# A change to a kernel

A Trainium2 kernel in raw Bass. Each change is traced through the code before it is run; then its result is given, and at the end why.

## The inputs

From the reference program:

~~~python
D_MODEL = 1024
BATCH = 1
SEQ = 512
DEPTH = 1
DEC_BATCH = 8
DEC_SEQ = 1
PAST_LEN = 2048
PAGE_SIZE = 128
HEAD_DIM = 64
MIX_WIDTH = D_MODEL
ATTN_WIDTH = MIX_WIDTH // 2
RWKV_WIDTH = MIX_WIDTH - ATTN_WIDTH
N_ATTN_HEADS = ATTN_WIDTH // HEAD_DIM
N_RWKV_HEADS = RWKV_WIDTH // HEAD_DIM
DILATED_PATTERNS = ((128, 1), (512, 4), (2048, 16))
MAX_WINDOW = max(w for w, _ in DILATED_PATTERNS)
ATTN_QBLOCK = 128
ROPE_THETA = 10000.0
DECAY_LORA = 64
AAA_LORA = 64
GATE_LORA = 128
RWKV_COLS = 3 * RWKV_WIDTH + DECAY_LORA + AAA_LORA + GATE_LORA
RWKV_SPLITS = (RWKV_WIDTH, 2 * RWKV_WIDTH, 3 * RWKV_WIDTH,
               3 * RWKV_WIDTH + DECAY_LORA, 3 * RWKV_WIDTH + DECAY_LORA + AAA_LORA)
IN_COLS = 3 * ATTN_WIDTH + RWKV_COLS
N_EXPERTS = 32
TOP_K = 4
D_EXPERT = D_MODEL
SWIGLU_ALPHA = 1.702
SWIGLU_LIMIT = 7.0
MOE_BLOCK = 128
NORM_EPS = 1e-6
GN_EPS = 64e-5
kernel_name = 'hymba_rwkv7_dilated_moe_step'
~~~

The reference program's inputs, by name, type and shape:

~~~text
x_prompt: float32 [1, 512, 1024]
x_sample: float32 [8, 1, 1024]
cache_k: float32 [1, 8, 2048, 8, 64]
cache_v: float32 [1, 8, 2048, 8, 64]
state_wkv: float32 [1, 8, 8, 64, 64]
state_shift: float32 [1, 8, 1792]
c_prompt: float32 [1, 1024]
c_sample: float32 [8, 1024]
w_ada: float32 [1, 1024, 6144]
b_ada: float32 [1, 6144]
norm1_g: float32 [1, 1024]
norm2_g: float32 [1, 1024]
w_in: float32 [1, 1024, 3328]
q_norm_g: float32 [1, 64]
k_norm_g: float32 [1, 64]
rwkv_mu: float32 [1, 1792]
rwkv_w0: float32 [1, 512]
rwkv_w2: float32 [1, 64, 512]
rwkv_a0: float32 [1, 512]
rwkv_a2: float32 [1, 64, 512]
rwkv_g2: float32 [1, 128, 512]
rwkv_k_k: float32 [1, 512]
rwkv_k_a: float32 [1, 512]
rwkv_r_k: float32 [1, 8, 64]
rwkv_ln_w: float32 [1, 512]
rwkv_ln_b: float32 [1, 512]
w_out: float32 [1, 1024, 1024]
router_w: float32 [1, 1024, 32]
router_b: float32 [1, 32]
moe_w_gu: float32 [1, 32, 1024, 2048]
moe_b_gu: float32 [1, 32, 2048]
moe_w_down: float32 [1, 32, 1024, 1024]
moe_b_down: float32 [1, 32, 1024]
~~~

## The kernel

This version passes the check below. Parts that the changes do not touch are left out, as marked.

~~~python
from contextlib import ExitStack
import numpy as np
import concourse.bass as bass
from concourse import mybir
F32 = mybir.dt.float32
BF16 = mybir.dt.bfloat16
I32 = mybir.dt.int32
ALU = mybir.AluOpType
ACT = mybir.ActivationFunctionType
AXX = mybir.AxisListType.X
P = 128
D = 1024
KT = D // P
SEQ = 512
NB = 8
NT = SEQ // P
TOK = SEQ + NB
HD = 64
NH = 8
AW = NH * HD
RC = 3 * AW + 256
RF = RC // P
PAST = 2048
EXPERTS = 32
TOPK = 4
# ... lines 26 to 30 left out
NSLOT = 6
# ... lines 32 to 35 left out
        self.whole, self.at = whole, 0
    def take(self, *dims, rows=P):
        n = int(np.prod(dims))
        v = self.whole[0:rows, self.at:self.at + n]
        self.at += n
        assert self.at <= self.whole.shape[1], self.at
        if len(dims) == 2:
            v = v.rearrange("p (a b) -> p a b", b=dims[1])
        if len(dims) == 3:
            v = v.rearrange("p (a b c) -> p a b c", b=dims[1], c=dims[2])
        return v
# ... lines 47 to 56 left out
def modulation(nc, io, m):
    NC = NB + 1
    SLAB = 6 * D
    SLABS = NSLOT * SLOT // SLAB
    COLS, GROUPS = 4, SLAB // 512 // 4
    with ExitStack() as ctx:
# ... lines 63 to 67 left out
        bias = a.take(GROUPS, 512)
# ... lines 69 to 71 left out
        a.at = m.scratch_at + (NT + 1) * D
# ... lines 73 to 97 left out
        def _(sp):
# ... lines 99 to 117 left out
        def _(act):
            act.dma_start(m.ident[:, :], io["ident"]).then_inc(consts_in, 16)
            act.wait_ge(cleared, 2)
            for j in range(COLS):
                src = io["b_ada"].rearrange("r (g j n) -> r j g n", j=COLS, n=512)[:, j]
                act.dma_start(bias[32 * j:32 * j + NC], src.broadcast_to([NC, GROUPS, 512])).then_inc(bias_in, 16)
            for i, (part, j0) in enumerate((("norm1_g", 2), ("norm2_g", 0))):
                for n in range(2):
                    rows = slice(32 * (j0 + n), 32 * (j0 + n) + NC)
                    act.dma_start(gains[rows, i, :], io[part][:, n * 512:(n + 1) * 512].broadcast_to([NC, 512])).then_inc(bias_in, 16)
            act.dma_start(levels, io["levels"]).then_inc(levels_in, 16)
            act.wait_ge(c_in, 32)
            nc.scalar.activation(c_sig, c_rows, ACT.Sigmoid).then_inc(sig_done, 1)
# ... lines 131 to 140 left out
        def _(pool):
            nc.gpsimd.memset(bias, 0.0).then_inc(cleared, 1)
# ... lines 143 to 146 left out
        def _(dve):
# ... lines 148 to 154 left out
            nc.vector.tensor_scalar(rstd, ss, 1.0 / D, NORM_EPS, ALU.mult, ALU.add).then_inc(mean_done, 1)
# ... lines 156 to 159 left out
            nc.vector.tensor_add(mod, m.psum[:, 0:GROUPS * 512].rearrange("p (g n) -> p g n", g=GROUPS), bias).then_inc(added, 1)
# ... lines 161 to 166 left out
        def _(pe):
# ... lines 168 to 183 left out
def projection(nc, io, m):
    with ExitStack() as ctx:
        sem = m.sem
        a = Arena(m.arena)
        a.at = m.scratch_at
        a.at += (NT + 1) * D
        h = m.h
        a.at = m.scratch_at
        qk = a.take(2, NT, AW)
        tmp = a.take(2, AW)
        a.at = m.rwkv_at
# ... lines 195 to 204 left out
        tables_in = sem("tables_in")
# ... lines 206 to 213 left out
        own = sem("vector_own")
# ... lines 215 to 225 left out
        def _(sp):
# ... lines 227 to 234 left out
            for t in range(NT + 1):
                r = rows_of(t)
                sp.wait_ge(roped, NT + 1 + t + 1)
                dst = io["k_prompt"][0, 0, t * P:(t + 1) * P] if t < NT else io["k_new"][0, :, 0]
                sp.dma_start(dst.rearrange("t h d -> t (h d)"), qk_of(1, t)[0:r, :]).then_inc(out_k, 16)
            for t in range(NT + 1):
                r = rows_of(t)
                sp.wait_ge(proj_copied, 2 * (NT + 1) + t + 1)
                dst = io["v_prompt"][0, 0, t * P:(t + 1) * P] if t < NT else io["v_new"][0, :, 0]
                sp.dma_start(dst.rearrange("t h d -> t (h d)"), qk_of(2, t)[0:r, :]).then_inc(m.out_v, 16)
            sp.wait_ge(out_k, 16 * (NT + 1))
        @block.scalar
        def _(act):
            act.dma_start(gain[:, 0, :], io["q_norm_g"].broadcast_to([P, HD])).then_inc(tables_in, 16)
            act.dma_start(gain[:, 1, :], io["k_norm_g"].broadcast_to([P, HD])).then_inc(tables_in, 16)
            act.dma_start(cos, io["cos"]).then_inc(tables_in, 16)
            act.dma_start(sin, io["sin"]).then_inc(tables_in, 16)
            for t in range(NT + 1):
                r = rows_of(t)
                act.wait_ge(ht_psum, t + 1)
                for half in range(2):
                    src = m.bank[(2 * t + half) % 4][:, 0:4 * r].rearrange("p (k c) -> p k c", k=4)
                    nc.scalar.copy(m.ht[:, 4 * half:4 * half + 4, cols_of(t)], src).then_inc(ht_copied, 1)
            for u, (n, t) in enumerate(units):
                r = rows_of(t)
                act.wait_ge(proj_mm, u + 1)
                nc.scalar.copy(qk_of(n, t)[0:r, :], m.bank[4 + u % 4][0:r, :]).then_inc(proj_copied, 1)
# ... lines 262 to 270 left out
        def _(dve):
            dve.wait_ge(rows_in, 64)
            for t in range(NT + 1):
                r = rows_of(t)
                rows = row_p if t < NT else row_s
                nc.vector.scalar_tensor_tensor(h[0:r, t, :], h[0:r, t, :], rstd[0:r, t:t + 1], rows[0:r, 1, :],
                                               ALU.mult, ALU.mult).then_inc(h_scaled, 1)
                dve.wait_ge(h_scaled, t + 1)
                nc.vector.tensor_add(h[0:r, t, :], h[0:r, t, :], rows[0:r, 0, :]).then_inc(h_done, 1)
            dve.wait_ge(tables_in, 64)
            done = 0
            def head_sums(u):
# ... lines 283 to 287 left out
                if u:
                    dve.wait_ge(own, done)
                    dve.wait_ge(roped, u)
                nc.vector.tensor_mul(tmp[0:r, 0, :], x, x).then_inc(own, 1)
                dve.wait_ge(own, done + 1)
                nc.vector.tensor_reduce(hs[0:r, u % 2, :], tmp[0:r, 0, :].rearrange("p (h d) -> p h d", d=HD),
                                        AXX, ALU.add).then_inc(own, 1)
                dve.wait_ge(own, done + 2)
                nc.vector.tensor_scalar(hs[0:r, u % 2, :], hs[0:r, u % 2, :], 1.0 / HD, NORM_EPS, ALU.mult,
                                        ALU.add).then_inc(own, 1)
                dve.wait_ge(own, done + 3)
                nc.vector.reciprocal(rn[0:r, u % 2, :], hs[0:r, u % 2, :]).then_inc(head_ms, 1)
                done += 3
            def rotate(u):
# ... lines 302 to 306 left out
                halves = x.rearrange("p (h s d) -> p h s d", h=NH, s=2)
# ... lines 308 to 310 left out
                nc.vector.tensor_mul(heads, heads, rn[0:r, u % 2, :].unsqueeze(2).broadcast_to([r, NH, HD])).then_inc(own, 1)
                dve.wait_ge(own, done + 1)
                nc.vector.tensor_mul(heads, heads, gain[0:r, n, :].unsqueeze(1).broadcast_to([r, NH, HD])).then_inc(own, 1)
                dve.wait_ge(own, done + 2)
                nc.vector.tensor_mul(c, halves, wide_of(cos)).then_inc(own, 1)
                nc.vector.tensor_mul(s, halves, wide_of(sin)).then_inc(own, 1)
                dve.wait_ge(own, done + 4)
                nc.vector.tensor_sub(halves[:, :, 0, :], c[:, :, 0, :], s[:, :, 1, :]).then_inc(own, 1)
                nc.vector.tensor_add(halves[:, :, 1, :], c[:, :, 1, :], s[:, :, 0, :]).then_inc(roped, 1)
# ... lines 320 to 324 left out
        def _(pe):
# ... lines 326 to 355 left out
def attention(nc, io, m):
    SCALE = 1.0 / 8.0
    G = 4
    assert HD == 64
    with ExitStack() as ctx:
        sem = m.sem
        w = Arena(m.wring)
        w.at = SLOT // 2
        vg = w.take(2 * 2, G, AW)
        kg = vg[:, 2:4]
        bias = w.take(SEQ)
# ... lines 367 to 369 left out
        a.at = m.scratch_at
# ... lines 371 to 387 left out
        tables_in = sem("tables_in")
# ... lines 389 to 425 left out
        GROUPS = 2 * RF
# ... lines 427 to 432 left out
        def _(sp):
            sp.dma_start(bias, io["attn_bias"]).then_inc(tables_in, 16)
            sp.dma_start(sbias, io["sample_bias"]).then_inc(tables_in, 16)
            sp.dma_start(own_mask, io["own_mask"]).then_inc(tables_in, 16)
            sp.wait_ge(pad_set, 1)
            def cache_rows(cache, new, dst, b, landed):
                past = cache[0, b].rearrange("t h d -> t (h d)")
                for g, (win, d) in enumerate(PATTERNS):
                    sp.dma_start(dst[:, g, :], past[PAST - win:PAST:d, :]).then_inc(landed, 16)
                sp.dma_start(dst[0:1, 3, :], new[b:b + 1, :]).then_inc(landed, 16)
# ... lines 443 to 462 left out
        def _(pool):
# ... lines 464 to 468 left out
        def _(act):
            def rwkv_columns(n):
                f, x = divmod(n, 2)
                act.wait_ge(rwkv_mm, n + 1)
                at = 1 + x * TOK // 2
                nc.scalar.copy(m.pp[:, f, at:at + TOK // 2], m.bank[2][:, 0:TOK // 2]).then_inc(rwkv_copied, 1)
            for s in range(U + 2):
                if s < U:
# ... lines 477 to 479 left out
                    nc.scalar.activation(prob[:, s % 3, 0:wid], prob[:, s % 3, 0:wid], ACT.Exp, bias=ntop[:, s:s + 1],
                                         scale=SCALE, accum_out=psum_of_p[:, s:s + 1]).then_inc(exp_done, 1)
                if s >= 2:
# ... lines 483 to 487 left out
                    nc.scalar.copy(prob_t[:, u % 2, 0:wid], m.bank[3 + u % 2][:, 0:wid]).then_inc(pt_copied, 1)
                if s < GROUPS:
                    rwkv_columns(s)
                if s == 3 * NB + 6:
                    act.wait_ge(centred, 1)
                    nc.scalar.activation(sc, sc, ACT.Exp, scale=SCALE).then_inc(sample_exp, 1)
# ... lines 494 to 496 left out
        def _(dve):
            nc.vector.memset(ones, 1.0).then_inc(pick_set, 1)
            nc.vector.tensor_copy(pick, m.ident[0:NB, 0:NB].unsqueeze(2).broadcast_to([NB, NB, P])).then_inc(pick_set, 1)
            nc.vector.memset(m.pp[:, :, 0:1], 0.0).then_inc(edge_set, 1)
            dve.wait_ge(tables_in, 48)
# ... lines 502 to 522 left out
            def sample_normalise():
                dve.wait_ge(sums_mm, 1)
                nc.vector.tensor_reduce(rsum.rearrange("p (b h) -> p b h", b=NB),
                                        m.bank[7][:, 0:NB * G * NH].rearrange("p (b g h) -> p b h g", b=NB, g=G),
                                        AXX, ALU.add).then_inc(summed, 1)
# ... lines 528 to 532 left out
            for s in range(U + 3):
# ... lines 534 to 543 left out
                if s < U:
# ... lines 545 to 548 left out
                    nc.vector.tensor_tensor_reduce(prob[:, s % 3, 0:wid], m.bank[s % 2][:, 0:wid], bias[:, SEQ - wid:SEQ],
                                                   1.0, -3.0e38, ALU.add, ALU.max, top[:, s:s + 1]).then_inc(top_done, 1)
                    dve.wait_ge(top_done, s + 1)
                    nc.vector.tensor_scalar(ntop[:, s:s + 1], top[:, s:s + 1], -SCALE, None, ALU.mult).then_inc(max_ready, 1)
                if 1 <= s <= U:
# ... lines 554 to 558 left out
                    nc.vector.tensor_scalar(prob[:, u % 3, 0:wid], prob[:, u % 3, 0:wid], rinv[:, u:u + 1], None,
                                            ALU.mult).then_inc(p_normed, 1)
# ... lines 561 to 575 left out
        def _(pe):
            def rwkv_columns(n):
# ... lines 578 to 582 left out
                cols = slot_view(m.wring, j, 512 if j < NSLOT else 256)
# ... lines 584 to 587 left out
            for s in range(U + 3):
# ... lines 589 to 601 left out
                if s < U:
# ... lines 603 to 605 left out
                    rows = slice(base(h), base(h) + HD)
                    nc.tensor.matmul(m.bank[s % 2][:, 0:(i + 1) * P], m.qt[rows, h // 2, i * P:(i + 1) * P],
                                     m.kt[rows, h // 2, 0:(i + 1) * P], start=True, stop=True).then_inc(scores_mm, 1)
# ... lines 609 to 649 left out
PAIRS = 4
UNITS = 4
REACH_AFTER = (1, 4)
LEVELS = 6
DECAY = float(np.exp(-0.5))
MU, W0, A0, KK_, KA, RK, LNW, LNB = 0, 14, 18, 22, 26, 30, 34, 38
N_PAR = 42
def rwkv(nc, io, m):
    with ExitStack() as ctx:
        sem = m.sem
        w = Arena(m.wring)
# ... lines 661 to 667 stand in the diff
        tri_at = w.at
        tri = w.take(3 * CHUNK)
        ident_c = w.take(CHUNK)
        head_pick = w.take(PAIRS, NH)
        w.at = 0
        lm, x_inv, x_inv_t = (w.take(NH, NT * CHUNK).rearrange("p u (t c) -> p u t c", t=NT) for _ in range(3))
        w.at = 0
        carry = w.take(PAIRS, SEQ).rearrange("p h (c k) -> p h c k", k=CHUNK)
        states = w.take(SEQ // CHUNK - 1, PAIRS * HD).rearrange("p c (h d) -> p c h d", h=PAIRS)
        state_rows = w.take(AW, rows=HD)
        w.at = 3 * PAIRS * TOK + PAIRS * NT * 2 * P
        fresh = w.take(PAIRS, SEQ).rearrange("p h (c d) -> p h c d", d=HD)
        reach = w.take(PAIRS, SEQ)
        w.at = 3 * PAIRS * TOK
        ys = w.take(PAIRS, TOK)
        y_sq = w.take(PAIRS, TOK)
        a = Arena(m.arena)
        a.at = m.rwkv_at
        g = a.take(PAIRS, TOK)
        r = a.take(PAIRS, TOK)
        nn_at = a.at
        k = a.take(PAIRS, TOK)
# ... lines 690 to 700 stand in the diff
        a.at = m.pp_at
        sx = a.take(6, AW, rows=NB)
        a.at = m.pp_at
        zmv = a.take(UNITS, 2 * NT * CHUNK).rearrange("p i (x t c) -> p i x t c", x=2, t=NT)
        s_st = a.take(32, HD)
        s_tmp = a.take(32, HD)
        head_rows = a.take(AW, rows=NH)
        inv = a.take(TOK, rows=NH)
        y_rows = m.small.take(AW, rows=NB)
        par = m.small.take(N_PAR)
        ka1 = m.small.take(PAIRS)
        sh = m.small.take(RF, NB)
        sh_rows = tmp_a.rearrange("p h t -> p (h t)")[0:NB, 0:RC]
        pend = m.small.take(PAIRS, SEQ // CHUNK)
        sp_in = m.small.take(5, HD)
# ... lines 716 to 723 stand in the diff
                 "score_mm lm_copied score_masked x_base xt_base x0_done z_mm z_copied xz_mm x_new xt_new uw_mm uw_copied "
                 "inner_mm fill_mm carry_read fresh_read reach_read chain_mm state_new y_mm y_copied state_psum state_rows_done wkv_out "
                 "mean_mm centred squared var_mm var_ready root_done inv_spread own normed scaled").split()
        q = {n: sem("rw_" + n) for n in names}
        cols = (slice(0, SEQ), slice(SEQ, TOK))
        block = ctx.enter_context(nc.Block())
        def half(s):
            return slice(HD * s, HD * s + HD)
        def score_bank(k):
            return m.bank[4 + k % 4]
        def by_parity(view, par):
            return view.rearrange("p h (t x c) -> p h t x c", t=NT, x=2)[:, :, :, par, :]
# ... lines 736 to 738 left out
        def _(sp):
            sp.dma_start(sh_rows, io["state_shift"][0]).then_inc(q["state_in"], 16)
            at = 0
            for src, n in ((io["rwkv_mu"], RF), (io["rwkv_w0"], 4), (io["rwkv_a0"], 4), (io["rwkv_k_k"], 4), (io["rwkv_k_a"], 4),
                           (io["rwkv_r_k"], 4), (io["rwkv_ln_w"], 4), (io["rwkv_ln_b"], 4)):
                flat = src[0].rearrange("h d -> (h d)") if len(src.shape) == 3 else src[0]
                sp.dma_start(par_rows[at:at + n, :], flat.rearrange("(n p) -> n p", p=P)).then_inc(q["tables_in"], 16)
                at += n
            sp.dma_start(lora_wa[0:HD, :], io["rwkv_w2"][0]).then_inc(q["lora_in"], 16)
            sp.dma_start(lora_wa[HD:P, :], io["rwkv_a2"][0]).then_inc(q["lora_in"], 16)
            sp.dma_start(lora_g, io["rwkv_g2"][0]).then_inc(q["lora_in"], 16)
            sp.dma_start(ones_blk, io["ones_blk"]).then_inc(q["ones_in"], 16)
            sp.dma_start(restart, io["restart"]).then_inc(q["ones_in"], 16)
            sp.dma_start(w.whole[:, tri_at:tri_at + 4 * CHUNK], io["tri"]).then_inc(q["ones_in"], 16)
            sp.dma_start(head_pick, io["head_pick"].rearrange("p (h n) -> p h n", h=PAIRS)).then_inc(q["ones_in"], 16)
            sp.wait_ge(q["shift_copied"], 4)
            sp.dma_start(io["shift_sample"][0], shift_rows[1:NB + 1, :]).then_inc(q["shift_out"], 16)
            sp.dma_start(io["shift_prompt"][0], shift_rows[0:1, :]).then_inc(q["shift_out"], 16)
            sp.wait_ge(q["mixed_rkv"], 1)
# ... lines 758 to 771 left out
            sp.dma_start(m.sy_dram.rearrange("b (p d) -> (b p) d", d=32), s_y).then_inc(q["s_y_out"], 16)
# ... lines 773 to 780 left out
        def _(pool):
# ... lines 782 to 784 left out
            nc.gpsimd.tensor_tensor(s_tmp, s_st, bc(2), ALU.mult).then_inc(q["s_ta"], 1)
            pool.wait_ge(q["s_ta"], 1)
            nc.gpsimd.tensor_tensor(s_st, s_st, bc(4), ALU.mult).then_inc(q["s_new"], 1)
            pool.wait_ge(q["s_sa_done"], 1)
            nc.gpsimd.tensor_tensor(s_tmp, bv(s_sa), bc(3), ALU.mult).then_inc(q["s_new"], 1)
            pool.wait_ge(q["s_new"], 2)
            nc.gpsimd.tensor_tensor(s_st, s_st, s_tmp, ALU.add).then_inc(q["s_new"], 1)
            pool.wait_ge(q["s_new"], 3)
            nc.gpsimd.tensor_tensor(s_tmp, bv(sv_in), bc(1), ALU.mult).then_inc(q["s_new"], 1)
            pool.wait_ge(q["s_new"], 4)
            nc.gpsimd.tensor_tensor(s_st, s_st, s_tmp, ALU.add).then_inc(q["s_new"], 1)
            pool.wait_ge(q["s_new"], 5)
# ... lines 797 to 820 stand in the diff
            act.wait_ge(q["scanned"], PAIRS)
            act.wait_ge(q["kk_inverse"], 1)
            nc.scalar.activation(tmp_b[:, :, 0:SEQ], cum[:, :, 0:SEQ], ACT.Exp, scale=-DECAY).then_inc(q["exp_p"], 1)
            for i in range(6):
                act.wait_ge(q["sx_psum"], i + 1)
                src = m.bank[i][0:NB, :]
                if i == 4:
                    last = nc.scalar.activation(sx[:, i, :], src, ACT.Exp, scale=-DECAY)
                elif i == 2:
                    last = nc.scalar.mul(sx[:, i, :], src, -1.0)
                else:
                    last = nc.scalar.copy(sx[:, i, :], src)
                last.then_inc(q["sx_done"], 1)
            act.wait_ge(q["pm_ready"], 1)
            nc.scalar.activation(tmp_a[:, :, 0:SEQ], tmp_a[:, :, 0:SEQ], ACT.Exp, scale=-DECAY).then_inc(q["exp_pm"], 1)
            act.wait_ge(q["ar_a"], 1)
            nc.scalar.activation(tmp_a[:, :, 0:SEQ], cum[:, :, 0:SEQ], ACT.Exp, scale=DECAY).then_inc(q["exp_m"], 1)
            for i, dst in enumerate((v_tok, a_tok, k_tok, b_tok)):
                for t in range(NT):
                    act.wait_ge(q["tok_psum"], i * NT + t + 1)
                    nc.scalar.copy(dst[:, t, :], m.bank[(i * NT + t) % 6][:, :]).then_inc(q["tok_done"], 1)
            def lower_scores(u):
                for k in (2 * u, 2 * u + 1):
                    act.wait_ge(q["score_mm"], k + 1)
                    nc.scalar.copy(lm[:, u, 2 * (k % 2):2 * (k % 2) + 2, :],
# ... lines 846 to 849 left out
            for turn in range(2):
# ... lines 851 to 860 left out
                for i in range(UNITS):
                    u = turn * UNITS + i
                    act.wait_ge(q["uw_mm"], u + 1)
                    nc.scalar.copy(uw[:, u].rearrange("p t c -> p (t c)"), m.bank[i]).then_inc(q["uw_copied"], 1)
            for two in range(2):
                act.wait_ge(q["fill_mm"], 2 * two + 2)
                for odd in range(2):
                    nc.scalar.copy(by_parity(fresh[:, 2 * two:2 * two + 2].rearrange("p h c d -> p h (c d)"), odd),
                                   packed(m.bank[6 + odd])).then_inc(q["fresh_read"], 1)
            for two in range(2):
                act.wait_ge(q["y_mm"], two + 1)
                for odd in range(2):
                    last = nc.scalar.copy(by_parity(ys[:, 2 * two:2 * two + 2, 0:SEQ], odd), packed(m.bank[2 * two + odd]))
            act.wait_ge(q["s_y_psum"], 1)
            nc.scalar.copy(ys[:, :, SEQ:TOK], m.bank[6][:, 0:PAIRS * NB].rearrange("p (h b) -> p h b", h=PAIRS)).then_inc(q["y_copied"], 1)
            act.wait_ge(q["var_ready"], 1)
            nc.scalar.activation(inv, inv, ACT.Sqrt).then_inc(q["root_done"], 1)
        @block.vector
        def _(dve):
            n_own = [0]
            def link(ins):
                n_own[0] += 1
                ins.then_inc(q["own"], 1)
                dve.wait_ge(q["own"], n_own[0])
            V = nc.vector
            dve.wait_ge(q["params_psum"], 1)
# ... lines 887 to 922 stand in the diff
            link(V.tensor_mul(k, k, tmp_b))
            dve.wait_ge(q["kk_norm"], 1)
            link(V.tensor_scalar(inv, inv, 1e-12, None, ALU.max))
            V.reciprocal(inv, inv).then_inc(q["kk_inverse"], 1)
            for h in range(PAIRS):
                last = V.scalar_tensor_tensor(tmp_a[:, h, :], r[:, h, :], par[:, RK + h:RK + h + 1], k[:, h, :], ALU.mult, ALU.mult)
            last.then_inc(q["bonus_in"], 1)
            dve.wait_ge(q["exp_p"], 1)
            by_tile = lambda x: x[:, :, 0:SEQ].rearrange("p h (t c) -> p h t c", t=NT)
            for h in range(PAIRS):
                last = V.tensor_mul(ar[:, h, :, 1, :], by_tile(r)[:, h], by_tile(tmp_b)[:, h])
            last.then_inc(q["ar_r"], 1)
            V.tensor_copy(pend, tmp_b[:, :, CHUNK - 1:SEQ:CHUNK])
            for h in range(PAIRS):
                dve.wait_ge(q["kk_spread"], h + 1)
                V.tensor_mul(kk[:, h, cols[0]], kk[:, h, cols[0]], m.bank[h][:, :])
            last = V.tensor_mul(kk[:, :, cols[1]], kk[:, :, cols[1]],
# ... lines 940 to 942 left out
            V.tensor_mul(ga, kk, ga).then_inc(q["keys_done"], 1)
# ... lines 944 to 946 left out
            for h in range(PAIRS):
                V.tensor_mul(r[:, h, cols[0]], m.bank[h][:, :], v[:, h, cols[0]])
                last = V.tensor_mul(r[:, h, cols[1]], m.bank[4 + h // 2][:, NB * (h % 2):NB * (h % 2) + NB], v[:, h, cols[1]])
            last.then_inc(q["bonus_done"], 1)
            dve.wait_ge(q["bonus_done"], 1)
            V.tensor_sub(tmp_a[:, :, 0:SEQ], cum[:, :, 0:SEQ], sw[:, :, 0:SEQ]).then_inc(q["pm_ready"], 1)
# ... lines 953 to 968 left out
            V.tensor_reduce(s_sa, s_tmp, AXX, ALU.add).then_inc(q["s_sa_done"], 1)
# ... lines 970 to 1004 left out
            V.tensor_reduce(s_y, s_tmp, AXX, ALU.add).then_inc(q["s_y_done"], 1)
# ... lines 1006 to 1027 left out
            for h in range(PAIRS + 1):
                dve.wait_ge(q["mean_mm"], h + 1 if h < PAIRS else PAIRS)
                part, total = (ys[:, h, cols[0]], m.bank[h][:, :]) if h < PAIRS else (ys[:, :, cols[1]], samples(m.bank[4]))
                link(V.scalar_tensor_tensor(part, total, -1.0 / HD, part, ALU.mult, ALU.add))
                V.tensor_mul(y_sq[:, h, cols[0]] if h < PAIRS else y_sq[:, :, cols[1]], part, part).then_inc(q["squared"], 1)
            dve.wait_ge(q["var_mm"], 1)
            V.tensor_scalar(inv[:, cols[0]], m.bank[5][0:NH, :], 1.0 / HD, GN_EPS, ALU.mult, ALU.add)
            link(V.tensor_scalar(inv[:, cols[1]], m.bank[6][0:NH, 0:NB], 1.0 / HD, GN_EPS, ALU.mult, ALU.add))
            V.reciprocal(inv, inv).then_inc(q["var_ready"], 1)
            dve.wait_ge(q["inv_spread"], 1)
            link(V.tensor_mul(ys[:, :, cols[1]], ys[:, :, cols[1]], samples(m.bank[6])))
            for h in range(PAIRS):
                dve.wait_ge(q["inv_spread"], h + 1)
                link(V.tensor_mul(ys[:, h, cols[0]], ys[:, h, cols[0]], m.bank[h][:, :]))
                link(V.tensor_scalar(ys[:, h, :], ys[:, h, :], par[:, LNW + h:LNW + h + 1], par[:, LNB + h:LNB + h + 1],
                                     ALU.mult, ALU.add))
                link(V.tensor_add(ys[:, h, :], ys[:, h, :], r[:, h, :]))
                V.tensor_mul(m.ct[:, 4 + h, :], ys[:, h, :], g[:, h, :])
        @block.tensor
        def _(pe):
            T = nc.tensor
            pe.wait_ge(q["tables_in"], 16 * 8)
            pe.wait_ge(q["state_in"], 16)
            T.transpose(m.bank[0][:, 0:N_PAR], par_rows, m.ident[0:N_PAR, 0:N_PAR])
            for f in range(RF):
                last = T.transpose(m.bank[1][:, f * NB:(f + 1) * NB], sh_rows[:, f * P:(f + 1) * P], m.ident[0:NB, 0:NB])
            last.then_inc(q["params_psum"], 1)
            for f in range(RF):
# ... lines 1056 to 1077 stand in the diff
                        pe.wait_ge(ready, h + 1)
                    T.matmul(prompt[0:NH, :], head_pick[:, h, :], src[:, h, cols[0]], start=(h == 0), stop=(h == PAIRS - 1))
                if ready is not None:
                    pe.wait_ge(ready, PAIRS + 1)
                for h in range(PAIRS):
                    last = T.matmul(sample[0:NH, 0:NB], head_pick[:, h, :], src[:, h, cols[1]], start=(h == 0),
                                    stop=(h == PAIRS - 1))
                return last
            def spread(done):
                for h in range(PAIRS):
                    T.matmul(m.bank[6][:, h * NB:(h + 1) * NB], head_rows[:, h * P:(h + 1) * P], inv[:, cols[1]],
                             start=True, stop=True)
                for h in range(PAIRS):
                    T.matmul(m.bank[h][:, :], head_rows[:, h * P:(h + 1) * P], inv[:, cols[0]], start=True,
                             stop=True).then_inc(done, 1)
# ... lines 1093 to 1097 left out
            for i, src in enumerate((r, k, kk, ga, sw, v)):
                for h in range(PAIRS):
                    last = T.transpose(m.bank[i][0:NB, h * P:(h + 1) * P], src[:, h, cols[1]], m.ident[:, :])
# ... lines 1101 to 1103 left out
            for h in range(PAIRS):
                T.matmul(m.bank[h][:, :], ones_blk, tmp_a[:, h, cols[0]], start=True, stop=True)
# ... lines 1106 to 1108 left out
            for i in range(4):
# ... lines 1110 to 1113 left out
                for t in range(NT):
# ... lines 1115 to 1117 left out
                    for h in range(PAIRS):
                        src = (v[:, h, t * P:(t + 1) * P], ar[:, h, t, 0, :], tmp_b[:, h, t * P:(t + 1) * P],
# ... lines 1120 to 1283 left out
def mix_and_route(nc, io, m):
    with ExitStack() as ctx:
        sem = lambda n: m.sem("mr_" + n)
        w = Arena(m.wring)
        w.at = 2 * SLOT
# ... lines 1289 to 1292 left out
        a.at = m.x2_at + (NT + 1) * D
# ... lines 1294 to 1330 left out
        def _(sp):
# ... lines 1332 to 1346 left out
            for t in range(NT + 1):
# ... lines 1348 to 1350 left out
                src = io["x_prompt"][0, t * P:(t + 1) * P, :] if t < NT else io["x_sample"][:, 0, :]
                sp.dma_start(xin[0:r, t % 2, :], src).then_inc(x_in[t % 2], 16)
# ... lines 1353 to 1368 left out
        def _(pool):
# ... lines 1370 to 1384 left out
        def _(act):
# ... lines 1386 to 1390 left out
            nc.scalar.copy(b_part[0], b_raw).then_inc(q["b_hi"], 1)
            for t in range(NT + 1):
# ... lines 1393 to 1406 left out
                nc.scalar.activation(m.weights[0:r, t * TOPK:(t + 1) * TOPK], top8[0:r, 0:TOPK], ACT.Exp,
                                     bias=ntop[0:r, :], accum_out=ss[0:r, t:t + 1]).then_inc(q["exp_done"], 1)
                if t == 0:
                    act.wait_ge(q["b_r1"], 1)
                    nc.scalar.copy(b_part[1], b_rest).then_inc(q["b_mid"], 1)
                if t == 1:
                    act.wait_ge(q["b_r2"], 1)
                    nc.scalar.copy(b_part[2], b_raw).then_inc(q["b_lo"], 1)
            act.wait_ge(q["tab_psum"], 1)
            nc.scalar.copy(m.gather_idx[:, :], m.bank[0][:, 0:BLOCKS + 1]).then_inc(q["idx_done"], 1)
        @block.vector
        def _(dve):
            n_own = [0]
            def link(ins):
                n_own[0] += 1
                ins.then_inc(q["own"], 1)
                dve.wait_ge(q["own"], n_own[0])
# ... lines 1424 to 1439 left out
            def norm_tile(t):
                r = rows_of(t)
                rows = rows_for(t)
# ... lines 1443 to 1448 left out
                V.tensor_add(h2[0:r, t % 2, :], h2[0:r, t % 2, :], rows[0:r, 1, :]).then_inc(q["h2_done"], 1)
# ... lines 1450 to 1454 left out
            for t in range(NT + 1):
# ... lines 1456 to 1465 left out
                V.tensor_scalar(ntop[0:r, :], top8[0:r, 0:1], -1.0, None, ALU.mult).then_inc(q["top_done"], 1)
# ... lines 1467 to 1470 left out
                V.tensor_reduce(chosen[0:r, t, :], mine.rearrange("p c e -> p e c"), AXX, ALU.add).then_inc(q["chosen_done"], 1)
# ... lines 1472 to 1504 left out
        def _(pe):
# ... lines 1506 to 1563 left out
def load_chunk(sp, io, m, e, i):
    if i < GU:
        src = io["moe_w_gu"][0].rearrange("e (k p) n -> e p k n", p=P)[bass.ds(e, 1), :, i, :]
        sp.dma_start(raw_chunk(m, i), src.rearrange("e p n -> (e p) n")).then_inc(m.chunk_in[i], 16)
    else:
        k = 2 * (i - GU)
        src = io["moe_w_down"][0].rearrange("e (k p) n -> e p k n", p=P)[bass.ds(e, 1), :, k:k + 2, :]
        sp.dma_start(raw_chunk(m, i).rearrange("p (k n) -> p k n", k=2), src.rearrange("e p k n -> (e p) k n"))\
            .then_inc(m.chunk_in[i], 16)
def experts(nc, io, m):
    LIMIT, ALPHA = 7.0, 1.702
    with ExitStack() as ctx:
# ... lines 1576 to 1618 left out
        def _(sp):
# ... lines 1620 to 1652 left out
        def _(pool):
# ... lines 1654 to 1669 left out
        def _(act):
            def gu_split(b, *chunks):
                for i in chunks:
# ... lines 1673 to 1677 left out
                    nc.scalar.copy(hi_of(i), raw_chunk(m, i)).then_inc(q["gu_hi"], 1)
            def dn_split(b, before):
                for i in range(DN):
                    act.wait_ge(m.chunk_in[GU + i], 16 * (b + 1))
                    act.wait_ge(q["gu_used"], GU * (before + 2) - RING + i + 1)
                    nc.scalar.copy(hi_of(GU + i), raw_chunk(m, GU + i)).then_inc(q["dn_hi"], 1)
            def xt_split(b):
                act.wait_ge(q["xt_psum"], b + 2)
                nc.scalar.copy(flat(xt_hi), tr_psum).then_inc(q["xt_hi_done"], 1)
            def act_split(b):
                act.wait_ge(q["actt_psum"], b + 1)
                nc.scalar.copy(flat(act_hi), tr_psum).then_inc(q["actt_hi_done"], 1)
            def sigmoid(b):
                act.wait_ge(q["gate_done"], b + 1)
                nc.scalar.activation(sig, gate, ACT.Sigmoid, scale=ALPHA).then_inc(q["sig_done"], 1)
            def rows_out(b):
                act.wait_ge(q["y_out"], 16 * (b + 1))
                act.wait_ge(q["dn_used"], DN * (b + 3))
                nc.scalar.copy(y, m.psum[:, 2 * D:3 * D]).then_inc(q["y_copied"], 1)
# ... lines 1697 to 1725 left out
        def _(dve):
# ... lines 1727 to 1745 left out
            def activate(b):
                dve.wait_ge(q["gu_free"], b + 2)
                dve.wait_ge(q["gate_done"], b + 1)
                V.scalar_tensor_tensor(up, up, 1.0, gate, ALU.add, ALU.mult).then_inc(q["prod_done"], 1)
# ... lines 1750 to 1777 left out
        def _(pe):
# ... lines 1779 to 1843 left out
def combine(nc, io, m):
    with ExitStack() as ctx:
# ... lines 1846 to 1857 left out
        def _(sp):
# ... lines 1859 to 1865 left out
            for t in range(NT + 1):
                r = rows_of(t)
                sp.wait_ge(total, t + 1)
                dst = io["y_prompt"][0, t * P:(t + 1) * P, :] if t < NT else io["y_sample"][:, 0, :]
                sp.dma_start(dst, x2[0:r, t, :]).then_inc(out, 16)
            sp.wait_ge(out, 16 * (NT + 1))
        @block.gpsimd
        def _(pool):
            def add_x2(t):
# ... lines 1875 to 1878 left out
                nc.gpsimd.tensor_tensor(x2[0:r, t, :], x2[0:r, t, :], acc[0:r, t % 2, :], ALU.add).then_inc(total, 1)
            for i in range((NT + 1) * TOPK):
                r = rows_of(i // TOPK)
                before, c = (i - 8) // TOPK, (i - 8) % TOPK
                if i >= 8 and c == 0:
                    pool.wait_ge(scaled, before + 1)
                elif i >= 8:
                    pool.wait_ge(added, (TOPK - 1) * before + c)
# ... lines 1887 to 1894 left out
        def _(act):
# ... lines 1896 to 1904 left out
        def _(dve):
# ... lines 1906 to 1920 left out
def program(nc, io, upto=99):
    with ExitStack() as ctx:
# ... lines 1923 to 1927 left out
        m.psum = ctx.enter_context(nc.psum_tensor("banks", [P, 8 * 512], F32))
        m.bank = [m.psum[:, i * 512:(i + 1) * 512] for i in range(8)]
# ... lines 1930 to 1950 left out
        m.pp = a.take(RF, 1 + TOK)
# ... lines 1952 to 1955 left out
        m.v_tok = a.take(NT, AW)
# ... lines 1957 to 1971 left out
        def sem(name):
            in_use.append(nc.alloc_semaphore(f"{m.stage}_{name}"))
# ... lines 1974 to 1996 left out
    row, col = np.arange(P)[:, None] % CHUNK, np.arange(CHUNK)[None, :]
# ... lines 1998 to 2023 left out
    tiles = lambda t: np.ascontiguousarray(t.reshape(NT + 1, P, -1).transpose(1, 0, 2)).astype(np.float32)
# ... lines 2025 to 2039 left out
~~~

## The check

Each version is built for the chip and then run in the instruction-level simulator with its race detector on. The run must end, and the outputs must be finite and agree with the reference within bounds. A version can fail by a data race, a semaphore race, a deadlock, NaN or inf, wrong values, a read of memory that it has not written, or a refusal by the build. The simulator fills memory that was never written with NaN and refuses most reads of bytes that still belong to an earlier tile.

## Change 1, to the kernel above

~~~diff
--- before.py
+++ after.py
@@ -661,7 +661,9 @@
         tmp_a, tmp_b, cum = (w.take(PAIRS, TOK) for _ in range(3))
         ar = w.take(PAIRS, NT * 2 * P).rearrange("p h (t x c) -> p h t x c", t=NT, x=2)
         bt, kt = w.take(PAIRS, SEQ), w.take(PAIRS, SEQ)
-        b_tok, k_tok, v_tok, a_tok = (w.take(NT, AW) for _ in range(4))
+        b_tok, k_tok = (w.take(NT, AW) for _ in range(2))
+        v_tok_at, v_tok, a_tok = w.at, w.take(NT, AW), w.take(NT, AW)
+        xl = w.whole[:, v_tok_at:v_tok_at + 2 * TOK].rearrange("p (n t) -> p n t", n=2)
         lora_wa, lora_g = w.take(AW), w.take(AW)
         ones_blk = w.take(P)
         restart = w.take(SEQ)
@@ -690,11 +692,8 @@
         v = a.take(PAIRS, TOK)
         ga = a.take(PAIRS, TOK)
         sw = a.take(PAIRS, TOK)
-        kk_at = a.at
         kk = a.take(PAIRS, TOK)
         par_rows = a.take(P, rows=N_PAR)
-        a.at = kk_at
-        xl = a.take(2, TOK)
         a.at = nn_at
         nn = a.take(NH, NT * 3 * CHUNK).rearrange("p u (t c) -> p u t c", t=NT)
         uw = a.take(NH, NT * 2 * HD).rearrange("p u (t c) -> p u t c", t=NT)
@@ -716,8 +715,9 @@
         sv_in = m.small.take(32)
         s_sa = m.small.take(32)
         s_y = m.small.take(32)
+        keep = s_y[:, 0:RF]
         shift_rows = cum.rearrange("p h t -> p (h t)")[0:NB + 1, 0:RC]
-        names = ("shift_psum shift_copied shift_out tables_in state_in params_psum params_done mixed_lora lora_act lora_in lora_mm gates_done ones_in "
+        names = ("before_mixed shift_psum shift_copied shift_out tables_in state_in params_psum params_done mixed_lora lora_act lora_in lora_mm gates_done ones_in "
                  "head_rows_in mixed_rkv kk_sq kk_sum kk_norm kk_inverse kk_spread kk_done keys_done scanned exp_p exp_pm exp_m pm_ready ar_r ar_a b_ready "
                  "em_used bar_ready tok_psum tok_done bonus_in bonus_psum bonus_done sx_psum sx_done sx_out sx_in "
                  "s_ta s_sa_done s_new s_tr s_y_done s_y_out s_y_in s_y_psum "
@@ -797,24 +797,39 @@
             nc.gpsimd.tensor_tensor(s_tmp, s_st, bc(0), ALU.mult).then_inc(q["s_tr"], 1)
         @block.scalar
         def _(act):
+            def before(dst, f0, f):
+                nc.scalar.activation(dst[:, f, 0:SEQ], m.pp[:, f0 + f, 0:SEQ], ACT.Copy,
+                                     scale=par[:, MU + f0 + f:MU + f0 + f + 1]).then_inc(q["before_mixed"], 1)
+            act.wait_ge(q["params_done"], 1)
+            for f in range(2):
+                before(xl, 12, f)
+            for f in range(4):
+                before(k, 4, f)
+            act.wait_ge(q["mixed_lora"], 1)
+            nc.scalar.activation(xl[0:HD, 0, :], xl[0:HD, 0, :], ACT.Tanh).then_inc(q["lora_act"], 1)
+            nc.scalar.activation(xl[:, 1, :], xl[:, 1, :], ACT.Sigmoid).then_inc(q["lora_act"], 1)
             act.wait_ge(q["shift_psum"], 1)
             for n in range(4):
                 c = min(512, RC - n * 512)
                 nc.scalar.copy(shift_rows[:, n * 512:n * 512 + c], m.bank[2 + n][0:NB + 1, 0:c]).then_inc(q["shift_copied"], 1)
-            act.wait_ge(q["mixed_lora"], 1)
-            nc.scalar.activation(xl[0:HD, 0, :], xl[0:HD, 0, :], ACT.Tanh).then_inc(q["lora_act"], 1)
-            nc.scalar.activation(xl[:, 1, :], xl[:, 1, :], ACT.Sigmoid).then_inc(q["lora_act"], 1)
-            act.wait_ge(q["params_done"], 1)
-            for y, (dst, func, bias0) in enumerate(((sw, ACT.Sigmoid, W0), (ga, ACT.Sigmoid, A0), (g, ACT.Identity, None))):
-                for h in range(PAIRS):
-                    i = y * PAIRS + h
-                    act.wait_ge(q["lora_mm"], i + 1)
-                    for c, src in ((cols[0], m.bank[i % 6][:, :]), (cols[1], m.bank[6 + i % 2][:, 0:NB])):
-                        if bias0 is None:
-                            last = nc.scalar.copy(dst[:, h, c], src)
-                        else:
-                            last = nc.scalar.activation(dst[:, h, c], src, func, bias=par[:, bias0 + h:bias0 + h + 1])
-                    last.then_inc(q["gates_done"], 1)
+            for i in range(2 * PAIRS):
+                h, dst, bias0 = i // 2, (sw, ga)[i % 2], (W0, A0)[i % 2]
+                act.wait_ge(q["lora_mm"], i + 1)
+                nc.scalar.activation(dst[:, h, cols[0]], m.bank[i][:, :], ACT.Sigmoid,
+                                     bias=par[:, bias0 + h:bias0 + h + 1]).then_inc(q["gates_done"], 1)
+                before((r, v)[i // 4], (0, 8)[i // 4], i % 4)
+            act.wait_ge(q["lora_mm"], 2 * PAIRS + 1)
+            for i in range(2 * PAIRS):
+                h, dst, bias0 = i // 2, (sw, ga)[i % 2], (W0, A0)[i % 2]
+                last = nc.scalar.activation(dst[:, h, cols[1]], m.bank[0][:, i * NB:(i + 1) * NB], ACT.Sigmoid,
+                                            bias=par[:, bias0 + h:bias0 + h + 1])
+            last.then_inc(q["gates_done"], 1)
+            for h in range(PAIRS):
+                act.wait_ge(q["lora_mm"], 2 * PAIRS + 2 + h)
+                nc.scalar.copy(g[:, h, cols[0]], m.bank[1 + h][:, :]).then_inc(q["gates_done"], 1)
+            act.wait_ge(q["lora_mm"], 3 * PAIRS + 2)
+            nc.scalar.copy(g[:, :, cols[1]], m.bank[5][:, 0:PAIRS * NB].rearrange("p (h b) -> p h b", h=PAIRS))\
+                .then_inc(q["gates_done"], 1)
             act.wait_ge(q["kk_sum"], 1)
             nc.scalar.activation(inv[:, cols[0]], m.bank[4][0:NH, :], ACT.Sqrt)
             nc.scalar.activation(inv[:, cols[1]], m.bank[5][0:NH, 0:NB], ACT.Sqrt).then_inc(q["kk_norm"], 1)
@@ -887,36 +902,35 @@
             link(V.tensor_copy(par, m.bank[0][:, 0:N_PAR]))
             V.tensor_copy(sh.rearrange("p f b -> p (f b)"), m.bank[1][:, 0:RF * NB]).then_inc(q["own"], 1)
             n_own[0] += 1
+            V.tensor_scalar(keep, par[:, MU:MU + RF], -1.0, 1.0, ALU.mult, ALU.add)
             V.tensor_scalar(ka1, par[:, KA:KA + PAIRS], -1.0, 1.0, ALU.mult, ALU.add).then_inc(q["params_done"], 1)
             dve.wait_ge(q["own"], n_own[0])
             cur_s = m.pp[:, :, SEQ + 1:]
             link(V.tensor_sub(sh, sh, cur_s))
             link(V.tensor_mul(sh, sh, par[:, MU:MU + RF].unsqueeze(2).broadcast_to([P, RF, NB])))
-            for dst, f0, nf, done in ((xl, 12, 2, q["mixed_lora"]), (k, 4, 4, None), (r, 0, 4, None), (v, 8, 4, q["mixed_rkv"])):
-                V.tensor_sub(dst[:, :, 0:SEQ], m.pp[:, f0:f0 + nf, 0:SEQ], m.pp[:, f0:f0 + nf, 1:SEQ + 1]).then_inc(q["own"], 1)
-                n_own[0] += 1
-                V.tensor_add(dst[:, :, SEQ:TOK], sh[:, f0:f0 + nf, :], cur_s[:, f0:f0 + nf, :]).then_inc(q["own"], 1)
-                n_own[0] += 1
-                dve.wait_ge(q["own"], n_own[0])
+            dve.wait_ge(q["params_done"], 1)
+            def mix(dst, f0, nf, begun):
+                V.tensor_add(dst[:, :, SEQ:TOK], sh[:, f0:f0 + nf, :], cur_s[:, f0:f0 + nf, :])
                 for f in range(nf):
-                    last = V.scalar_tensor_tensor(dst[:, f, 0:SEQ], dst[:, f, 0:SEQ], par[:, MU + f0 + f:MU + f0 + f + 1],
-                                                  m.pp[:, f0 + f, 1:SEQ + 1], ALU.mult, ALU.add)
-                if done is None:
-                    link(last)
-                else:
-                    last.then_inc(done, 1)
-            dve.wait_ge(q["mixed_rkv"], 1)
-            dve.wait_ge(q["lora_mm"], 3 * PAIRS)
+                    dve.wait_ge(q["before_mixed"], begun + f + 1)
+                    last = V.scalar_tensor_tensor(dst[:, f, 0:SEQ], m.pp[:, f0 + f, 1:SEQ + 1], keep[:, f0 + f:f0 + f + 1],
+                                                  dst[:, f, 0:SEQ], ALU.mult, ALU.add)
+                return last
+            mix(xl, 12, 2, 0).then_inc(q["mixed_lora"], 1)
+            link(mix(k, 4, 4, 2))
             for h in range(PAIRS):
                 last = V.tensor_scalar(kk[:, h, :], k[:, h, :], par[:, KK_ + h:KK_ + h + 1], None, ALU.mult)
             link(last)
             V.tensor_mul(tmp_a, kk, kk).then_inc(q["kk_sq"], 1)
+            link(mix(r, 0, 4, 6))
+            mix(v, 8, 4, 10).then_inc(q["mixed_rkv"], 1)
+            dve.wait_ge(q["mixed_rkv"], 1)
             dve.wait_ge(q["gates_done"], 2 * PAIRS)
             dve.wait_ge(q["ones_in"], 64)
             dve.wait_ge(q["shift_out"], 32)
             for h in range(PAIRS):
                 V.tensor_tensor_scan(cum[:, h, 0:SEQ], restart, sw[:, h, 0:SEQ], 0.0, ALU.mult, ALU.add).then_inc(q["scanned"], 1)
-            dve.wait_ge(q["params_done"], 1)
+            dve.wait_ge(q["gates_done"], 2 * PAIRS + 1)
             for h in range(PAIRS):
                 last = V.tensor_scalar(tmp_b[:, h, :], ga[:, h, :], par[:, KA + h:KA + h + 1], ka1[:, h:h + 1], ALU.mult, ALU.add)
             link(last)
@@ -1056,22 +1070,34 @@
                 last = T.transpose(m.bank[2 + f // 4][0:NB + 1, (f % 4) * P:(f % 4 + 1) * P], m.pp[:, f, SEQ:SEQ + NB + 1],
                                    m.ident[:, :])
             last.then_inc(q["shift_psum"], 1)
-            pe.wait_ge(q["shift_copied"], 4)
             pe.wait_ge(q["lora_in"], 48)
             pe.wait_ge(q["lora_act"], 2)
             pe.wait_ge(q["params_done"], 1)
-            for y in range(3):
-                for h in range(PAIRS):
-                    i = y * PAIRS + h
-                    if i >= 2:
-                        pe.wait_ge(q["gates_done"], max(i - 5, i - 1))
-                    rows = (slice(0, HD), slice(HD, P), slice(0, P))[y]
-                    wts = (lora_wa if y < 2 else lora_g)[rows, h * P:(h + 1) * P]
-                    T.matmul(m.bank[i % 6][:, :], wts, xl[rows, y // 2, cols[0]], start=True, stop=True)
-                    T.matmul(m.bank[6 + i % 2][:, 0:NB], wts, xl[rows, y // 2, cols[1]], start=True, stop=True).then_inc(q["lora_mm"], 1)
+            halves = (slice(0, HD), slice(HD, P))
+            for i in range(2 * PAIRS):
+                h, rows = i // 2, halves[i % 2]
+                if i == 2:
+                    pe.wait_ge(q["shift_copied"], 4)
+                T.matmul(m.bank[i][:, :], lora_wa[rows, h * P:(h + 1) * P], xl[rows, 0, cols[0]], start=True,
+                         stop=True).then_inc(q["lora_mm"], 1)
+            pe.wait_ge(q["gates_done"], 1)
+            for i in range(2 * PAIRS):
+                h, rows = i // 2, halves[i % 2]
+                last = T.matmul(m.bank[0][:, i * NB:(i + 1) * NB], lora_wa[rows, h * P:(h + 1) * P], xl[rows, 0, cols[1]],
+                                start=True, stop=True)
+            last.then_inc(q["lora_mm"], 1)
+            for h in range(PAIRS):
+                pe.wait_ge(q["gates_done"], h + 2)
+                T.matmul(m.bank[1 + h][:, :], lora_g[:, h * P:(h + 1) * P], xl[:, 1, cols[0]], start=True,
+                         stop=True).then_inc(q["lora_mm"], 1)
+            pe.wait_ge(q["gates_done"], 6)
+            for h in range(PAIRS):
+                last = T.matmul(m.bank[5][:, h * NB:(h + 1) * NB], lora_g[:, h * P:(h + 1) * P], xl[:, 1, cols[1]],
+                                start=True, stop=True)
+            last.then_inc(q["lora_mm"], 1)
             pe.wait_ge(q["ones_in"], 64)
             pe.wait_ge(q["kk_sq"], 1)
-            pe.wait_ge(q["gates_done"], 3 * PAIRS)
+            pe.wait_ge(q["gates_done"], 3 * PAIRS + 2)
             def head_sums(src, prompt, sample, ready=None):
                 for h in range(PAIRS):
                     if ready is not None:
~~~

### Trace

1. The hunks in order.
   - Hunk 1: `xl` moves into the wring over `v_tok` (2*TOK = 1040 of 2048 columns).
   - Hunk 2: the old `xl` alias on `kk` goes.
   - Hunk 3: `keep = s_y[:, 0:RF]`, and a semaphore `before_mixed`.
   - Hunk 4 (scalar): `before()` writes mu*previous into `xl`, `k`, `r`, `v`. Shift copies move after Tanh/Sigmoid. Gates are re-counted over banks 0..7, then 0, 1..4 and 5.
   - Hunk 5 (vector): `keep` is written. `mix()` replaces the old loop. The wait on `lora_mm` 12 goes, the wait on `params_done` moves up before `mix()`, and a wait on `gates_done` 9 comes.
   - Hunk 6 (tensor): 8 prompt matmuls, 8 sample matmuls into bank 0, 4 gate matmuls into banks 1..4, 4 sample ones into bank 5.

2. Hunk 1: does `xl` hit live bytes? The tuple evaluates left to right, so `v_tok_at` is `w.at` before the take: 6240 + 4096 + 4096 + 4096 = 18528. The overlays `lm` and its two neighbours end at 3*2048 = 6144. `fresh`/`reach` start at 10336 and end at 14432, over `bt` and `kt`. `v_tok` is first written by ScalarE after `tok_psum`, which TensorE raises after all its reads of `xl`. Closed.

3. Hunk 2: `kk` is now written while TensorE may still read `xl`. They no longer share bytes, so dropping `dve.wait_ge(q["lora_mm"], 3 * PAIRS)` exposes nothing there. `par_rows` and `nn_at` keep their offsets.

4. Hunk 3: RF = 1792/128 = 14 of 32 columns. VectorE writes `keep`, then `ka1` raises `params_done`, and VectorE waits for it before `mix`. `s_y` is rewritten much later by `V.tensor_reduce(s_y, s_tmp, ...)`, behind VectorE's own wait on `mixed_rkv`, which its last read of `keep` raises. Closed.

5. `before_mixed` by hand. `xl` gives 1, 2; `k` gives 3..6. Gate trips i = 0..3 write `r` (7..10), and i = 4..7 write `v` (11..14). The `mix` calls start from 0, 2, 6, 10: `xl` f=0 waits for 1, `k` f=0 for 3, `r` f=3 for 10, `v` f=3 for 14. They match. Values: mu*prev + (1-mu)*cur equals the old mu*(prev-cur)+cur. The sample columns come from `sh + cur_s`, disjoint from ScalarE's columns 0:SEQ.

6. Legality of `activation(..., ACT.Copy, scale=par[:, ...])`: the scale is a [P,1] SBUF pointer, which the Trainium skill's ScalarE page lists as an operand form. Source and destination are fp32 in SBUF. Closed as far as the printed lines go.

7. Can the reordered ScalarE block hang? TensorE needs `lora_act` 2 for its first matmul. ScalarE reaches it after `before(k)` and `mixed_lora`, which needs only `before_mixed` 2. TensorE raises `shift_psum` before that wait. At i = 2 it waits for `shift_copied` 4, which ScalarE supplies before the gate loop. VectorE's `mix(r)` waits on gate trips that depend only on `lora_mm`. No cycle.

8. `mixed_rkv` releases sync to go on. It is raised after `v` f=3, which required `before_mixed` 14, so ScalarE's reads of `m.pp` are over. The lines that follow that wait are left out.

9. Bank reuse across engines. Banks 0 and 1 held the parameters and shift. `params_done` follows both copies on VectorE, and TensorE waits for it. Banks 2..5 are covered by `shift_copied` 4. Bank 0 again: `gates_done` 1. Bank 1+h: `gates_done` h+2, where trip i = 1+h raises exactly h+2. Bank 5: `gates_done` 6. `lora_mm` runs 8, 9, 10..13, 14, and ScalarE waits for 9, 10+h, 14. `gates_done` runs 8, 9, 10..13, 14, and TensorE's final wait is 3*4+2 = 14. VectorE scans `sw` after 8 and reads all of `ga` after 9. All match.

10. Is the sample loop safe inside TensorE? It runs i = 0..7 with `rows = halves[i % 2]` and writes `m.bank[0][:, i * NB:(i + 1) * NB]`. Trip 0 contracts `lora_wa[0:64]` with `xl[0:64]` into columns 0..7. Trip 1 contracts rows 64..127 into columns 8..15 of the same bank. Trip 7 is again on rows 64..127. No wait stands between consecutive trips, and the only increment is on the last. The operands start at partitions 0 and 64, so the trips alternate between two row tiles, all into bank 0 over all 128 partitions.

11. Does issue order close this? The Trainium skill's PSUM page says different row tiles cannot access the same bank at once and that software must synchronise them. It reports a measured collision error from four fp32 columns per matmul; here there are eight. Its TensorE page says that matmuls on different row groups run concurrently, starting about 4 ns apart, while completing in order. Order of completion does not prevent simultaneous access. Disjoint columns do not help, because the conflict is by bank and quadrant.

12. Was this pair separated earlier? The removed loop put y = 0 (rows 0:64) in trips 0..3 and y = 1 (rows 64:128) in 4..7. The sample output went to bank 6 + i%2, behind `gates_done` >= i-1. Trip 4 into bank 6 waited for gate 3, so trip 2's output there had been read. That wait leaves with the loop. The surviving code also reads its two parities from distinct banks, as in `packed(m.bank[6 + odd])`.

13. The other new matmuls. Prompt trips alternate row tiles but have eight separate banks. The `lora_g` loops use all 128 rows, so bank 5 has one row tile. `start=True` repeats in bank 0 clear only bits, and nothing accumulates. Going from sample trip 7 to bank 1 changes bank. Only step 10 stays open.

14. Weighing: counts, aliases and values agree, and no hang appears. One fault remains, on every schedule: back-to-back matmuls from row tiles 0 and 64 into PSUM bank 0 with no wait between them. If the simulator's detector follows row tiles, a PSUM bank conflict in that loop is the first failure. The doubt is whether it treats two TensorE writes in queue order as ordered. The forecast is a bank conflict, with modest confidence.

Verdict before the run: it fails with a data race (chance of passing: 40 in 100).

### Result

The version failed with a data race.

~~~text
PsumBankConflict: PSUM bank conflict (core 0): PE WRITE(banks) and the earlier PE WRITE(banks) both use PSUM bank 0, partitions 0-31, and nothing orders them: the earlier instruction is PE instruction #823 and engine PE is only synchronized with PE instructions through #815. PSUM collision: two Tensor Engine matmuls from different row tiles (stationary operands at SBUF partitions 0 and 64, tiling mode 64x128) write the same PSUM bank quadrant (partitions 0-127 and 0-127) without ordering. The PE array runs different row tiles of one tiling mode concurrently; on trn2 this is NRT error 1004 (PSUM_COLLISION) at 4 or more fp32 columns per matmul and silently wrong sums at 1-2 columns.
Prior Instruction I-3262 :  PE Matmult wait:S[rwkv_rw_gates_done]>=1 out=[dt.float32@banks_set:[[4096, 128], [1, 8]]] in=[dt.float32@weight_ring_set+19040:[[24576, 64], [1, 8]], dt.float32@weight_ring_set+22624:[[24576, 64], [1, 128]]] start_tensor_calc=True stop_tensor_calc=True tile_size=(64, 128) tile_position=(0, 0) 
Current Instruction I-3263 :  PE Matmult out=[dt.float32@banks_set+8:[[4096, 128], [1, 8]]] in=[dt.float32@weight_ring_set+1591904:[[24576, 64], [1, 8]], dt.float32@weight_ring_set+1595488:[[24576, 64], [1, 128]]] start_tensor_calc=True stop_tensor_calc=True tile_size=(64, 128) tile_position=(64, 0) 
~~~

## Trying a fix

Step 10 found it: instructions #823 (I-3262) and I-3263 are sample trips 0 and 1, from SBUF partitions 0 and 64, both into bank 0. A repair must give each parity its own free bank. Bank 6 is free at `gates_done` 7 and has no other use before `gates_done` 14.

~~~diff
--- before.py
+++ after.py
@@ -822,5 +822,5 @@
             for i in range(2 * PAIRS):
                 h, dst, bias0 = i // 2, (sw, ga)[i % 2], (W0, A0)[i % 2]
-                last = nc.scalar.activation(dst[:, h, cols[1]], m.bank[0][:, i * NB:(i + 1) * NB], ACT.Sigmoid,
+                last = nc.scalar.activation(dst[:, h, cols[1]], m.bank[6 * (i % 2)][:, i * NB:(i + 1) * NB], ACT.Sigmoid,
                                             bias=par[:, bias0 + h:bias0 + h + 1])
             last.then_inc(q["gates_done"], 1)
@@ -1081,8 +1081,8 @@
                 T.matmul(m.bank[i][:, :], lora_wa[rows, h * P:(h + 1) * P], xl[rows, 0, cols[0]], start=True,
                          stop=True).then_inc(q["lora_mm"], 1)
-            pe.wait_ge(q["gates_done"], 1)
+            pe.wait_ge(q["gates_done"], 7)
             for i in range(2 * PAIRS):
                 h, rows = i // 2, halves[i % 2]
-                last = T.matmul(m.bank[0][:, i * NB:(i + 1) * NB], lora_wa[rows, h * P:(h + 1) * P], xl[rows, 0, cols[1]],
+                last = T.matmul(m.bank[6 * (i % 2)][:, i * NB:(i + 1) * NB], lora_wa[rows, h * P:(h + 1) * P], xl[rows, 0, cols[1]],
                                 start=True, stop=True)
             last.then_inc(q["lora_mm"], 1)
~~~

Bank 0 now receives only rows 0:64 and bank 6 only rows 64:128 in the sample loop. Prompt trip 6, from the other row tile, has been read from bank 6 at `gates_done` 7. That count needs only `lora_mm` 7, already issued, so no cycle forms. No increments change, and the final wait on 14 still covers the bank 6 reads. The remaining risk is a hidden fault in the earlier `kk_sq` or in left-out lines. Chance of passing: 83 in 100.

The patched version passed the check.

The run confirms that the two parities no longer meet in one bank without a wait and that no further fault stops the check; the patched version was not run on a chip. The patch cures the fault. Separate banks were not the only possible repair, as the forecast's "must" has it: a wait that orders trips of different row tiles within one bank would also satisfy the rule. The patch gives up an overlap: the sample matmuls now stand behind seven gates instead of one, and the `lora_g` ones queued behind them behind seven instead of two to six. Bank 1 at `gates_done` 2 would keep more of it, with the gate banks and waits shifted by one.

## Why change 1 failed

The rule that decides the case is on the Trainium skill's PSUM page: different row tiles may not access one bank and quadrant at the same time, and software must order them. Disjoint columns do not help.

Before the change, sample trips of different row tiles that shared bank 6 or 7 were kept apart by the wait on `gates_done` of i - 1.

The hazard is one of the chip too: the page reports error 1004 at four or more columns.

The trace in hindsight. Steps 10, 11 and 12 decided it and hold: the path into bank 0, the rule, and the wait that the removed loop had.

The failing run settles the doubt in step 14: the detector does not take queue order as ordering two row tiles. The patched version's pass bears out the choice of separate banks. The counts of 8, 9, 10 to 13 and 14 in step 9 needed no change; only the wait before the sample loop moved, from 1 to 7. Steps 6 and 8 rested partly on left-out lines.

To carry over. When matmuls from different row tiles of one tiling mode, such as the two 64-row halves here, are packed into shared PSUM, check that no two row tiles write one bank and quadrant without a wait or an explicit drain between them, even at disjoint columns.
